# A change to a kernel

A Trainium2 kernel in raw Bass. Each change is traced through the code before it is run; then its result is given, and at the end why.

## The inputs

From the reference program:

~~~python
D_MODEL = 1024
BATCH = 1
SEQ = 256
DEPTH = 2
GRID_W = 64
CTX_LEN = 256
N_MIXERS = 2
NORM_EPS = 1e-6
N_MOD = 6
SSD_D_INNER = 2 * D_MODEL
SSD_HEAD_DIM = 64
SSD_N_HEADS = SSD_D_INNER // SSD_HEAD_DIM
SSD_N_GROUPS = 4
SSD_D_STATE = 128
SSD_CONV = 5
SSD_CHUNK = 128
SSD_CONV_DIM = SSD_D_INNER + 2 * SSD_N_GROUPS * SSD_D_STATE
SSD_IN_DIM = SSD_D_INNER + SSD_CONV_DIM + 2 * SSD_N_HEADS
ATT_HEAD_DIM = 64
ATT_Q_HEADS = D_MODEL // ATT_HEAD_DIM
ATT_KV_HEADS = 4
ATT_GROUP = ATT_Q_HEADS // ATT_KV_HEADS
ATT_Q_BLOCK = 128
ATT_SCALE = ATT_HEAD_DIM ** -0.5
ROPE_THETA = 10000.0
ATT_QKV_DIM = (ATT_Q_HEADS + 2 * ATT_KV_HEADS) * ATT_HEAD_DIM
MOE_GROUPS = 4
MOE_EXPERTS_PER_GROUP = 8
MOE_EXPERTS = MOE_GROUPS * MOE_EXPERTS_PER_GROUP
MOE_TOP_K = 2
MOE_D_FF = D_MODEL // 2
MOE_ROW_BLOCK = 256
N_SSD_LAYERS = (DEPTH + 1) // 2
N_ATT_LAYERS = DEPTH // 2
kernel_name = "hybrid_ssd_gqa_hmoe_dit"
~~~

The reference program's inputs, by name, type and shape:

~~~text
x: float32 [1, 256, 1024]
c: float32 [1, 1024]
ctx: float32 [1, 256, 1024]
c_ctx: float32 [1024]
mod_w: float32 [2, 1024, 6144]
mod_b: float32 [2, 6144]
norm1_g: float32 [2, 1024]
norm2_g: float32 [2, 1024]
ssd_w_in: float32 [1, 1024, 5184]
ssd_conv_w: float32 [1, 5, 3072]
ssd_conv_b: float32 [1, 3072]
ssd_dt_bias: float32 [1, 2, 32]
ssd_a_log: float32 [1, 2, 32]
ssd_d: float32 [1, 32]
ssd_norm_g: float32 [1, 2048]
ssd_w_out: float32 [1, 2048, 1024]
att_w_qkv: float32 [1, 1024, 1536]
att_q_gain: float32 [1, 64]
att_k_gain: float32 [1, 64]
att_w_o: float32 [1, 1024, 1024]
moe_w_group: float32 [2, 1024, 4]
moe_b_group: float32 [2, 4]
moe_w_router: float32 [2, 1024, 32]
moe_b_router: float32 [2, 32]
moe_w_gate: float32 [2, 32, 1024, 512]
moe_w_up: float32 [2, 32, 1024, 512]
moe_w_down: float32 [2, 32, 512, 1024]
~~~

## The kernel

This version passes the check below. Parts that the changes do not touch are left out, as marked.

~~~python
from contextlib import ExitStack
import numpy as np
import concourse.bass as bass
from concourse import mybir
ALU = mybir.AluOpType
ACT = mybir.ActivationFunctionType
AX = mybir.AxisListType.X
F32 = mybir.dt.float32
I32 = mybir.dt.int32
U32 = mybir.dt.uint32
P = 128
D = 1024
KD = D // P
SEQ = 256
NT = 2 * SEQ // P
# ... lines 16 to 19 left out
COLS = 512
MODU = NMOD * D // COLS
MODC = 4 * COLS
MODG = NMOD * D // MODC
DI = 2048
HEADS, HD, GROUPS, NS = 32, 64, 4, 128
HG = HEADS // GROUPS
TAPS = 5
XBC = DI + 2 * GROUPS * NS
NCH = XBC // P
GW = DI // GROUPS
QH, KVH = 16, 4
E, EG, EPG, F = 32, 4, 8, 512
BR = 64
C_ID, C_LE, C_GT, C_GE, C_LT, C_ONE, C_IOTA = (i * P for i in range(7))
# ... lines 35 to 41 left out
C_N = C_PICK + 8
SKIP = 8192
def overflow_blocks(tokens):
    return (2 * tokens - 1) // BR
def consts_array():
# ... lines 47 to 50 left out
    for half, w, r in np.ndindex(2, 2, 2):
        pick[32 * (2 * w + half) + r, half, w, r] = 1
    e = np.broadcast_to(np.arange(E)[None], (P, E))
    half, row = np.divmod(np.arange(P)[:, None], BR)
    to = 2 * (np.arange(E)[None] * BR + row) + half - SKIP
    return np.concatenate([*parts, tok, e, e * BR, np.zeros((P, P)), row, to, pick.reshape(P, 8)], 1).astype(np.float32)
def rope_array():
    half = HD // 2
# ... lines 59 to 64 left out
def hybrid_block(nc, a, out):
    ctx = ExitStack()
    with ctx:
        def sem(name):
            return ctx.enter_context(nc.semaphore(name))
        def sb(name, shape, dt=F32):
            return ctx.enter_context(nc.sbuf_tensor(name, shape, dt))
        def dram(name, shape):
            return nc.dram_tensor(name, shape, F32, kind="Internal").ap()
        RING3 = 3 * SLOT
        mem = sb("mem", [P, RING3 + 38912])
        def region(at, size, pattern=None, parts=P, **dims):
            v = mem[0:parts, at:at + size]
            return v.rearrange(pattern, **dims) if pattern else v
        A0 = RING3
        A_XROW, A_AT, A_BCT, A_Y, A_H, A_WORK = A0, A0 + 8192, A0 + 12288, A0 + 18432, A0 + 26624, A0 + 30720
        ring_at = [0, SLOT, 2 * SLOT, A0, A0 + SLOT, A0 + 2 * SLOT]
        consts = sb("consts", [P, C_N])
        smalls = sb("smalls", [P, 512])
        sm_at = [0]
        def small(size, pattern=None, **dims):
            v = smalls[:, sm_at[0]:sm_at[0] + size]
            sm_at[0] += size
            assert sm_at[0] <= 512
            return v.rearrange(pattern, **dims) if pattern else v
        ident = consts[:, C_ID:C_ID + P]
# ... lines 91 to 96 stand in the diff
        for u in range(XBC // COLS):
            mine, other = (0, 2) if u % 2 == 0 else (2, 0)
# ... lines 99 to 101 left out
        U_EARLY = {unit: n for n, unit in enumerate(early)}
        U_Z = len(early)
        U_WOUT = U_Z + 4
# ... lines 105 to 111 left out
        order6 = [order3[(first6 - U_Z + j) % 3] for j in range(3)] + [3, 4, 5]
        def slot_of(n):
            if n < U_Z:
                return early_slots[n]
            return order3[(n - U_Z) % 3] if n < first6 else order6[(n - first6) % 6]
# ... lines 117 to 126 left out
        z_mm = sem("z_mm")
# ... lines 128 to 155 left out
        def unit(n, pattern="p (k n) -> p k n", **dims):
            dims = dims or {"k": KD}
            at = ring_at[slot_of(n)]
            return mem[:, at:at + SLOT].rearrange(pattern, **dims)
        def unit_wait(eng, n):
            eng.wait_ge(ring_in[slot_of(n)], 16 * use_of[n])
# ... lines 162 to 200 left out
        mhalf = small(4)
# ... lines 202 to 207 left out
        def bc(v, axis, n):
            v = v.unsqueeze(axis)
            return v.to_broadcast([n if i == axis else m for i, m in enumerate(v.shape)])
        def link(dve, ins):
            chain[0] += 1
            ins.then_inc(dve_chain, 1)
            dve.wait_ge(dve_chain, chain[0])
        mrow = region(A_Y, 1024, "p (b n) -> p b n", b=2)
        mbias = region(A_Y + 1024, 1024, "p (b n) -> p b n", b=2)
        NG = 2 * MODG
        mod_zero = sem("mod_zero")
        mod_ev = sem("mod_ev")
# ... lines 220 to 273 left out
        xin = region(A_H, NT * D, "p (t d) -> p t d", t=NT)
        xn = [region(at, 4096, "p (t d) -> p t d", t=NT) for at in (A_Y + 4096, A_WORK)]
        aT = [region(at, 4096, "p (k n) -> p k n", k=KD) for at in (A_AT, A_BCT + 6144)]
# ... lines 277 to 353 left out
        def norm1_pe(pe, l):
            if l:
                pe.wait_ge(moe_out, 1)
            for i in range(8):
                s, kp = divmod(i, 4)
# ... lines 359 to 364 left out
                for kk in range(2):
                    for t in range(2):
                        c = kk * SEQ + t * P
                        tp = nc.tensor.transpose(psum[N1B[i % 6]][:, c:c + P], xn[l][:, 2 * s + t, 2 * kp + kk::KD],
                                                 ident)
                tp.then_inc(n1_tp, 1)
        def mod_cols_pe(pe):
            pe.wait_ge(mod_ev, 1)
            for k in range(KD):
                for half in range(2):
                    mm = nc.tensor.matmul(psum[6][64 * half:64 * half + 64, 4 * k:4 * k + 4], lhsT=mrow[:, 0, k::KD],
# ... lines 376 to 382 stand in the diff
        PADW = SEQ + TAPS - 1
        cin = region(A_WORK, 4 * PADW, "p (b s n) -> p b s n", b=2, s=2)
        cacc = region(A_WORK + 1040, 1024, "p (b n) -> p b n", b=2)
        cxT = region(A_WORK + 2064, 1024, "p (b n) -> p b n", b=2)
        convw = region(A_WORK + 3088, NCH * TAPS, "p (c j) -> p c j", c=NCH)
        convb = region(A_WORK + 3208, NCH)
        wdt = region(A_Y + 3072, KD * 64, "p (k n) -> p k n", k=KD)
        sw_in = sem("sw_in")
        cv_pad = sem("cv_pad")
        cv_in = sem("cv_in")
        cv_out = sem("cv_out")
        cv_silu = sem("cv_silu")
        cv_tp = sem("cv_tp")
        cv_row = sem("cv_row")
        DECAYS_AT = 3
        NROW = 20
        def conv_pe(pe):
            def transposes(c):
                pe.wait_ge(cv_silu, c + 1)
                if c >= 2:
                    pe.wait_ge(cv_row, c - 1)
                for t in range(NT):
                    src = cxT[:, c % 2, t * P:(t + 1) * P] if c < 16 else BT[:, c - 16, t * P:(t + 1) * P]
                    tp = nc.tensor.transpose(psum[4 + c % 2][:, t * P:(t + 1) * P], src, ident)
# ... lines 407 to 410 left out
            for c in range(NCH):
                if c == DECAYS_AT:
                    decay_pe(pe)
                if c % 4 == 0:
                    unit_wait(pe, U_EARLY["xbc", c // 4])
                w = unit(U_EARLY["xbc", c // 4])
                if c >= 2:
                    pe.wait_ge(cv_in, c - 1)
                for k in range(KD):
                    mm = nc.tensor.matmul(psum[c % 2][:, :], lhsT=w[:, k, (c % 4) * P:(c % 4 + 1) * P],
                                          rhs=aT[0][:, k, :], start=(k == 0), stop=(k == KD - 1))
                mm.then_inc(cv_mm, 1)
                if 2 <= c < NROW + 2:
                    transposes(c - 2)
                mod_pe(pe, mod_after(c))
        def conv_act(act):
            act.wait_ge(cv_pad, 2)
# ... lines 428 to 433 stand in the diff
                        act.wait_ge(cv_out, c - 1)
                    nc.scalar.activation(cin[:, c % 2, :, 2:2 + SEQ], psum[c % 2][:, :].rearrange(
                        "p (s n) -> p s n", s=2), ACT.Copy).then_inc(cv_in, 1)
                if 1 <= c < NCH + 1:
                    d = c - 1
                    act.wait_ge(cv_out, d + 1)
                    if 2 <= d < 16:
                        act.wait_ge(cv_tp, d - 1)
                    to = cxT[:, d % 2, :] if d < 16 else BT[:, d - 16, :] if d < 20 else CT[:, d - 20, :]
                    nc.scalar.activation(to, cacc[:, d % 2, :], ACT.Silu, bias=convb[:, d:d + 1]).then_inc(cv_silu, 1)
# ... lines 444 to 450 stand in the diff
            for b in range(2):
                nc.vector.memset(cin[:, b, :, :], 0.0).then_inc(cv_pad, 1)
            dve.wait_ge(sw_in, 16 * 5)
            for c in range(NCH):
                if c == DECAYS_AT:
                    decay_dve(dve)
                dve.wait_ge(cv_in, c + 1)
                if c >= 2:
                    dve.wait_ge(cv_silu, c - 1)
# ... lines 460 to 465 left out
                        link(dve, st)
                st.then_inc(cv_out, 1)
# ... lines 468 to 474 stand in the diff
        dtb = region(A_WORK + 5632, 64)
        alog = region(A_WORK + 5696, 64)
        nega = region(A_WORK + 5760, 64)
        dt_mm = sem("dt_mm")
        dt_x = sem("dt_x")
        dt_u = sem("dt_u")
        dt_w = sem("dt_w")
        dt_l = sem("dt_l")
# ... lines 483 to 488 stand in the diff
            for t in range(NT):
                for k in range(KD):
                    mm = nc.tensor.matmul(psum[7][:, t * 64:(t + 1) * 64], lhsT=aT[0][:, k, t * P:(t + 1) * P],
                                          rhs=wdt[:, k, :], start=(k == 0), stop=(k == KD - 1))
            mm.then_inc(dt_mm, 1)
        def dt_dve(dve):
            x, r, w, m, u, lg = tmp6
            dve.wait_ge(dt_mm, 1)
            link(dve, nc.vector.tensor_tensor(x.rearrange("p (t n) -> p t n", t=NT),
                                              psum[7][:, 0:256].rearrange("p (t n) -> p t n", t=NT),
                                              bc(dtb, 1, NT), ALU.add))
# ... lines 500 to 510 left out
            link(dve, nc.vector.tensor_tensor(w, w, u, ALU.mult))
# ... lines 512 to 520 stand in the diff
        def dt_act(act):
            x, r, w, m, u, lg = tmp6
            act.wait_ge(sw_in, 16 * 5)
            nc.scalar.activation(nega, alog, ACT.Exp).then_inc(dt_u, 1)
            act.wait_ge(dt_x, 1)
            nc.scalar.activation(u, w, ACT.Exp, scale=-1.0).then_inc(dt_u, 1)
            act.wait_ge(dt_w, 1)
            nc.scalar.activation(lg, w, ACT.Ln).then_inc(dt_l, 1)
        def decay_act(act):
            for d in range(2):
                act.wait_ge(ex_mm, d + 1)
                nc.scalar.activation(EX[:, d].rearrange("p t w h -> p (t w h)"), psum[7][:, 0:384],
                                     ACT.Exp).then_inc(ex_ev, 1)
        def decay_pe(pe):
            pe.wait_ge(dt_A, 1)
# ... lines 536 to 562 stand in the diff
        sc_mix = sem("sc_mix")
        sc_y = sem("sc_y")
# ... lines 565 to 700 stand in the diff
        gn_ms = sem("gn_ms")
        gn_rs = sem("gn_rs")
        gn_y = sem("gn_y")
# ... lines 704 to 828 stand in the diff
        mA = region(M0 + 2048, 2048, "p (s d) -> p s d", s=2)
# ... lines 830 to 835 left out
        NR = EG + E
# ... lines 837 to 910 left out
        def norm2_pool(pool, l):
# ... lines 912 to 918 stand in the diff
            mod_wait(pool, NG if l else MODG)
            for s in range(ns):
                pool.dma_start(mA[:, s, :], mod_dram[l, s:s + 1, 4 * D:5 * D].to_broadcast([P, D])).then_inc(n2_in, 16)
                pool.dma_start(mB[:, s, :], mod_dram[l, s:s + 1, 3 * D:4 * D].to_broadcast([P, D])).then_inc(n2_in, 16)
            pool.dma_start(gain2, a["norm2_g"][l:l + 1, :].to_broadcast([P, D])).then_inc(n2_in, 16)
            pool.dma_start(wrt[:, :, 0:EG], a["moe_w_group"][l].rearrange("(p k) n -> p k n", k=KD)).then_inc(n2_in, 16)
            pool.dma_start(wrt[:, :, EG:], a["moe_w_router"][l].rearrange("(p k) n -> p k n", k=KD)).then_inc(n2_in, 16)
            pool.dma_start(brt[:, 0:EG], a["moe_b_group"][l:l + 1, :].to_broadcast([P, EG])).then_inc(n2_in, 16)
            pool.dma_start(brt[:, EG:], a["moe_b_router"][l:l + 1, :].to_broadcast([P, E])).then_inc(n2_in, 16)
            pool.wait_ge(n2_ms, l + 1)
            nc.gpsimd.tensor_tensor(rstd[:, :], ms[:, :], mhalf[:, :], ALU.pow).then_inc(n2_rstd, 1)
            for s in range(ns):
                pool.dma_start(gate2[:, s, :], mod_dram[l, s:s + 1, 5 * D:6 * D].to_broadcast([P, D])).then_inc(n2_g2, 16)
        N2_IN = [16 * 9, 16 * 16]
        def norm2_act(act, l):
            nt, t0 = tiles[l], base_t[l]
            for t in range(nt):
                mixer_done(act, l, t)
                if t == 0 and l == 0:
                    act.wait_ge(gn_tp, 16)
# ... lines 939 to 952 left out
        def norm2_pe(pe, l):
# ... lines 954 to 958 left out
            def logits(t):
# ... lines 960 to 962 left out
                for k in range(KD):
                    mm = nc.tensor.matmul(psum[6][:, t * NR:(t + 1) * NR], lhsT=fT[:, t % 2, k, :], rhs=wrt[:, k, :],
                                          start=(k == 0), stop=(k == KD - 1))
                mm.then_inc(rt_lg, 1)
            for t in range(nt):
                pe.wait_ge(n2_f, t0 + t + 1)
                for half in range(2):
                    if t >= 1:
                        pe.wait_ge((n2_ea, n2_ed)[half], t0 + t)
                    for k in range(4):
                        tp = nc.tensor.transpose(psum[4 + half][:, k * P:(k + 1) * P], frow[:, t % 2, 4 * half + k::KD],
# ... lines 974 to 1113 left out
        HF = F // 2
# ... lines 1115 to 1503 left out
            def turn(i):
                pe.wait_ge(at_p, i + 1)
                if i >= 2:
                    pe.wait_ge(at_pe, i - 1)
                for k in range(NT):
                    tp = nc.tensor.transpose(psum[2 + i % 2][:, k * P:(k + 1) * P], prob[:, i % 2, k * P:(k + 1) * P], ident)
                tp.then_inc(at_pt, 1)
# ... lines 1511 to 1573 left out
        def attn_dve(dve):
# ... lines 1575 to 1614 left out
            def evac(i):
                dve.wait_ge(at_pt, i + 1)
                if i >= 2:
                    dve.wait_ge(at_pv, i - 1)
                V.tensor_copy(probT[:, i % 2].rearrange("p k n -> p (k n)"), psum[2 + i % 2][:, :]).then_inc(at_pe, 1)
# ... lines 1620 to 1637 left out
            for i in range(2 * NTL):
                u, t = divmod(i, NTL)
                cs = slice(u * COLS, (u + 1) * COLS)
# ... lines 1641 to 1666 left out
        def _(sp):
# ... lines 1668 to 1670 left out
            for n in range(U_MOE[0]):
                load_unit(sp, n)
                if n == U_Z + 2:
# ... lines 1674 to 1680 left out
            for t in range(NTL):
                sp.wait_ge(cb_x, NT + t + 1)
                sp.dma_start(out[0, t * P:(t + 1) * P, :], xin[:, t, :]).then_inc(out_st, 16)
            sp.wait_ge(out_st, 16 * NTL)
        @block.gpsimd
        def _(pool):
            pool.dma_start(xin[:, 0:2, :], a["x"][0].rearrange("(t p) d -> p t d", p=P)).then_inc(x_in, 16)
            pool.dma_start(xin[:, 2:4, :], a["ctx"][0].rearrange("(t p) d -> p t d", p=P)).then_inc(x_in, 16)
            pool.dma_start(wdt, a["ssd_w_in"][0, :, DI + XBC:].rearrange("(p k) n -> p k n", k=KD)).then_inc(sw_in, 16)
            pool.dma_start(convw, a["conv_w"]).then_inc(sw_in, 16)
# ... lines 1691 to 1696 stand in the diff
            norm1_pool(pool, 0)
# ... lines 1698 to 1704 stand in the diff
            norm1_rstd_pool(pool, 1)
            attn_pool(pool)
# ... lines 1707 to 1709 left out
        def _(act):
            act.wait_ge(s_c, 32)
            for r in range(2):
                nc.scalar.activation(silu_c[:, :, r], craw[:, r, :], ACT.Silu).then_inc(s_silu_c, 1)
            norm1_square_act(act, 0)
            norm1_act(act, 0)
# ... lines 1716 to 1722 stand in the diff
            norm1_act(act, 1)
            attn_act(act)
# ... lines 1725 to 1727 left out
        def _(pe):
# ... lines 1729 to 1732 left out
            scan_pe(pe)
# ... lines 1734 to 1760 left out
~~~

## The check

Each version is built for the chip and then run in the instruction-level simulator with its race detector on. The run must end, and the outputs must be finite and agree with the reference within bounds. A version can fail by a data race, a semaphore race, a deadlock, NaN or inf, wrong values, a read of memory that it has not written, or a refusal by the build. The simulator fills memory that was never written with NaN and refuses most reads of bytes that still belong to an earlier tile.

## Change 1, to the kernel above

~~~diff
--- before.py
+++ after.py
@@ -91,6 +91,7 @@
         psum = [ctx.enter_context(nc.psum_tensor(f"bank{i}", [P, COLS], F32)) for i in range(8)]
         mod_dram = dram("mod_dram", [2, 2, NMOD * D])
         f_dram = dram("f_dram", [NT * P, D])
+        ac_dram = dram("ac_dram", [2, NT, GROUPS, HG * P])
         MOD_FIRST = 4
         early = [("mod", q) for q in range(MOD_FIRST)]
         early_slots = [1, 2, 0, 1]
@@ -376,7 +377,7 @@
                                           rhs=consts[:, C_PICK + 4 * half:C_PICK + 4 * half + 4], start=True, stop=True,
                                           skip_group_check=True)
             mm.then_inc(n1_mc, 1)
-        xrow = region(A_XROW, 8192, "p (t c) -> p t c", t=NT)
+        xrow = region(A_XROW, 8192, "p (g t c) -> p g t c", g=GROUPS, t=NT)
         BT = region(A_BCT, 2048, "p (g n) -> p g n", g=GROUPS)
         CT = region(A_BCT + 2048, 2048, "p (g n) -> p g n", g=GROUPS)
         Brow = region(A_BCT + 4096, 2048, "p (t g n) -> p t g n", t=NT, g=GROUPS)
@@ -428,6 +429,11 @@
             for c in range(NCH + 3):
                 if c == DECAYS_AT:
                     decay_act(act)
+                if c == DECAYS_AT + 1:
+                    for d in range(2):
+                        act.wait_ge(ex_ac, d + 1)
+                        act.dma_start(ac_dram[d].rearrange("t g (r n) -> (t g r) n", r=HG), acT[:, d, :]).then_inc(
+                            ac_st, 16)
                 if c < NCH:
                     act.wait_ge(cv_mm, c + 1)
                     if c >= 2:
@@ -444,7 +450,7 @@
                 if 3 <= c < NROW + 3:
                     d = c - 3
                     act.wait_ge(cv_tp, d + 1)
-                    to = xrow[:, :, d * P:(d + 1) * P] if d < 16 else Brow[:, :, d - 16, :]
+                    to = xrow[:, d // 4, :, d % 4 * P:(d % 4 + 1) * P] if d < 16 else Brow[:, :, d - 16, :]
                     nc.scalar.activation(to, psum[4 + d % 2][:, :].rearrange("p (t n) -> p t n", t=NT),
                                          ACT.Copy).then_inc(cv_row, 1)
         def conv_dve(dve):
@@ -468,7 +474,9 @@
                 mod_dve(dve, mod_after(c))
         dtT = A_WORK + 6144
         dt = region(dtT, 256, "p (t d h) -> p t d h", t=NT, d=2)
-        dtA = region(dtT + 256, 256, "p (t d h) -> p t d h", t=NT, d=2)
+        dtA = region(dtT + 256, 256, "p (d t h) -> p d t h", t=NT, d=2)
+        negac = region(A_Y + 7168, 256, "p (d t h) -> p d t h", t=NT, d=2)
+        acT = region(A_Y + 7424, 256, "p (d n) -> p d n", d=2)
         EX = region(dtT + 512, 768, "p (d t w h) -> p d t w h", d=2, t=NT, w=3)
         wend = region(dtT + 1280, 256, "p (d t h) -> p d t h", d=2, t=NT)
         tmp6 = [region(A_WORK + 4096 + 256 * i, 256) for i in range(6)]
@@ -483,6 +491,8 @@
         dt_A = sem("dt_A")
         ex_mm = sem("ex_mm")
         ex_ev = sem("ex_ev")
+        ex_ac = sem("ex_ac")
+        ac_st = sem("ac_st")
         wend_ok = sem("wend_ok")
         def dt_pe(pe):
             pe.wait_ge(sw_in, 16 * 5)
@@ -512,9 +522,14 @@
             dtf = dt.rearrange("p t d h -> p (t d h)")
             link(dve, nc.vector.tensor_tensor(dtf, w, r, ALU.add))
             link(dve, nc.vector.tensor_scalar(nega, nega, -1.0, None, ALU.mult))
-            nc.vector.tensor_tensor(dtA.rearrange("p t d h -> p t (d h)"), dt.rearrange("p t d h -> p t (d h)"),
-                                    bc(nega, 1, NT), ALU.mult).then_inc(dt_A, 1)
+            nc.vector.tensor_tensor(dtA.rearrange("p d t h -> p t d h"), dt,
+                                    bc(nega.rearrange("p (d h) -> p d h", d=2), 1, NT), ALU.mult).then_inc(dt_A, 1)
         def decay_dve(dve):
+            for d in range(2):
+                dve.wait_ge(ex_mm, d + 1)
+                rows = psum[7][:, 0:384].rearrange("p (t w h) -> p t w h", t=NT, w=3)
+                nc.vector.tensor_scalar(negac[:, d], rows[:, :, 0, :], -1.0, None, ALU.mult)
+                nc.vector.tensor_copy(acT[:, d, :], psum[7][:, 384:512]).then_inc(ex_ac, 1)
             dve.wait_ge(ex_ev, 2)
             for d in range(2):
                 nc.vector.tensor_tensor(wend[:, d], EX[:, d, :, 1, :], dt[:, :, d, :], ALU.mult).then_inc(wend_ok, 1)
@@ -536,27 +551,45 @@
             for d in range(2):
                 if d:
                     pe.wait_ge(ex_ev, 1)
+                    pe.wait_ge(ex_ac, 1)
                 upto, after = ((C_LE, C_GT), (C_GE, C_LT))[d]
                 for t in range(NT):
                     for w, c in enumerate((upto, after, C_ONE)):
                         at = (t * 3 + w) * HEADS
                         mm = nc.tensor.matmul(psum[7][:, at:at + HEADS], lhsT=consts[:, c:c + P],
-                                              rhs=dtA[:, t, d, :], start=True, stop=True)
+                                              rhs=dtA[:, d, t, :], start=True, stop=True)
+                mm = nc.tensor.matmul(psum[7][:, 384:512], lhsT=dtA[:, d].rearrange("p t h -> p (t h)"),
+                                      rhs=consts[:, upto:upto + P], start=True, stop=True)
                 mm.then_inc(ex_mm, 1)
-        y = region(A_Y, 8192, "p (t c) -> p t c", t=NT)
-        h = region(A_H, 4096, "p (d g n) -> p d g n", d=2, g=GROUPS)
-        RU = region(A_WORK, 2048, "p (b r n) -> p b r n", b=2, r=HG)
-        EB = region(A_WORK + 2048, 2048, "p (b r n) -> p b r n", b=2, r=HG)
+        y = region(A_WORK, 4096, "p (b t n) -> p b t n", b=2, t=NT)
         xdt = region(A_WORK + 4096, 1024, "p (b r n) -> p b r n", b=2, r=HG)
         xw = region(A_WORK + 5120, 1024, "p (b r n) -> p b r n", b=2, r=HG)
-        cbm = sb("cbm", [P, P])
         ytmp = region(A_WORK + 7680, COLS)
+        zs = region(A_Y, 1024, "p (b n) -> p b n", b=2)
+        xd = region(A_Y + 1024, 1024, "p (b r n) -> p b r n", b=2, r=HG)
+        acB = region(A_Y + 2048, 2048, "p (b r n) -> p b r n", b=2, r=HG)
+        EB = region(A_Y + 4096, 2048, "p (b r n) -> p b r n", b=2, r=HG)
+        h = region(A_Y + 6144, 1024, "p (d n) -> p d n", d=2)
+        cbm = region(A_Y + 7680, 512, "p (t d n) -> p t d n", t=2, d=2)
+        yT = region(A_XROW, 8192, "p (c n) -> p c n", c=16)
+        otmp = region(A_WORK + 4096, 1024, "p (b n) -> p b n", b=2)
+        gate1 = region(A_BCT, 2048, "p (s d) -> p s d", s=2)
+        dskip = small(HEADS)
+        ngain = small(16)
+        gss = small(16, "p (g t) -> p g t", g=GROUPS)
+        gms = small(16, "p (g t) -> p g t", g=GROUPS)
+        grs = small(16, "p (g t) -> p g t", g=GROUPS)
         STEPS = [(0, 2), (1, 3), (0, 3), (1, 2), (0, 0), (1, 1), (0, 1), (1, 0)]
-        ITEMS = [(d, t, g, s) for s, (d, t) in enumerate(STEPS) for g in range(GROUPS)]
-        sc_ru = sem("sc_ru")
+        FIRST = (0, 1, 4, 5)
+        SK, NH = len(STEPS), len(STEPS) - 2
+        NI = GROUPS * SK
+        ZT = [3, 2, 1, 0]
+        GATED = {2: 0, 3: 1, 6: 2, 7: 3}
+        sc_in = sem("sc_in")
+        sc_ac = [sem(f"sc_ac{i}") for i in range(2)]
         sc_xdt = sem("sc_xdt")
         sc_xw = sem("sc_xw")
-        sc_seg = sem("sc_seg")
+        sc_xd = sem("sc_xd")
         sc_cb = sem("sc_cb")
         sc_e = sem("sc_e")
         sc_cbm = sem("sc_cbm")
@@ -565,136 +598,7 @@
         sc_st = sem("sc_st")
         sc_yev = sem("sc_yev")
         sc_h = sem("sc_h")
-        NI = len(ITEMS)
-        NST = NI - 2 * GROUPS
-        def heads(v, g):
-            return v[:, g * HG:(g + 1) * HG]
-        def scan_pool(pool):
-            pool.wait_ge(cv_row, NROW)
-            pool.wait_ge(cv_silu, NCH)
-            pool.wait_ge(wend_ok, 2)
-            for i, (d, t, g, s) in enumerate(ITEMS):
-                b = i % 2
-                x_g = xrow[:, t, g * GW:(g + 1) * GW].rearrange("p (r n) -> p r n", r=HG)
-                if i >= 2:
-                    pool.wait_ge(sc_seg, i - 1)
-                tri = (C_LE, C_GE)[d]
-                nc.gpsimd.tensor_tensor(RU[:, b], bc(heads(dtA[:, t, d], g), 2, P), bc(consts[:, tri:tri + P], 1, HG),
-                                        ALU.mult).then_inc(sc_ru, 1)
-                if i >= 2:
-                    pool.wait_ge(sc_y, i - 1)
-                nc.gpsimd.tensor_tensor(xdt[:, b], x_g, bc(heads(dt[:, t, d], g), 2, HD), ALU.mult).then_inc(sc_xdt, 1)
-                if i < NST:
-                    if i >= 2:
-                        pool.wait_ge(sc_st, i - 1)
-                    nc.gpsimd.tensor_tensor(xw[:, b], x_g, bc(heads(wend[:, d, t], g), 2, HD), ALU.mult).then_inc(
-                        sc_xw, 1)
-        def scan_pe(pe):
-            def head(i):
-                d, t, g, s = ITEMS[i]
-                b = i % 2
-                pe.wait_ge(sc_ru, i + 1)
-                if i >= 2:
-                    pe.wait_ge(sc_e, 2 * (i - 1))
-                c = (C_GT, C_LT)[d]
-                for q in range(2):
-                    mm = nc.tensor.matmul(psum[2 * b + q][:, :], lhsT=consts[:, c:c + P],
-                                          rhs=RU[:, b, 4 * q:4 * q + 4, :].rearrange("p r n -> p (r n)"),
-                                          start=True, stop=True)
-                mm.then_inc(sc_seg, 1)
-                if i >= 1:
-                    pe.wait_ge(sc_cbm, i)
-                nc.tensor.matmul(psum[4][:, 0:P], lhsT=BT[:, g, t * P:(t + 1) * P], rhs=CT[:, g, t * P:(t + 1) * P],
-                                 start=True, stop=True).then_inc(sc_cb, 1)
-            pe.wait_ge(cv_silu, NCH)
-            pe.wait_ge(cv_row, NROW)
-            pe.wait_ge(ex_ev, 2)
-            pe.wait_ge(mod_ev, NG)
-            pe.wait_ge(cv_in, NCH)
-            head(0)
-            for i, (d, t, g, s) in enumerate(ITEMS):
-                if i + 1 < NI:
-                    head(i + 1)
-                b = i % 2
-                pe.wait_ge(sc_mix, i + 1)
-                pe.wait_ge(sc_xdt, i + 1)
-                if i >= 1:
-                    pe.wait_ge(sc_yev, i)
-                if s >= 2:
-                    pe.wait_ge(sc_h, i - 8 + 1)
-                    nc.tensor.matmul(psum[6][:, :], lhsT=CT[:, g, t * P:(t + 1) * P], rhs=h[:, d, g, :],
-                                     start=True, stop=True)
-                for r in range(HG):
-                    mm = nc.tensor.matmul(psum[5][:, r * HD:(r + 1) * HD], lhsT=EB[:, b, r, :], rhs=xdt[:, b, r, :],
-                                          start=True, stop=True)
-                mm.then_inc(sc_y, 1)
-                if i < NST:
-                    pe.wait_ge(sc_xw, i + 1)
-                    if i >= 1:
-                        pe.wait_ge(sc_h, i)
-                    nc.tensor.matmul(psum[7][:, :], lhsT=Brow[:, t, g, :],
-                                     rhs=xw[:, b].rearrange("p r n -> p (r n)"), start=True, stop=True).then_inc(
-                        sc_st, 1)
-        def scan_act(act):
-            for i in range(NI):
-                b = i % 2
-                act.wait_ge(sc_seg, i + 1)
-                if i >= 2:
-                    act.wait_ge(sc_y, i - 1)
-                for q in range(2):
-                    nc.scalar.activation(EB[:, b, 4 * q:4 * q + 4, :].rearrange("p r n -> p (r n)"),
-                                         psum[2 * b + q][:, :], ACT.Exp).then_inc(sc_e, 1)
-        def scan_dve(dve):
-            def tail(i):
-                d, t, g, s = ITEMS[i]
-                first = s in (0, 1, 4, 5)
-                y_g = y[:, t, g * GW:(g + 1) * GW]
-                dve.wait_ge(sc_y, i + 1)
-                if s < 2:
-                    nc.vector.tensor_copy(y_g, psum[5][:, :]).then_inc(sc_yev, 1)
-                else:
-                    link(dve, nc.vector.tensor_tensor(ytmp.rearrange("p (r n) -> p r n", r=HG),
-                                                      psum[6][:, :].rearrange("p (r n) -> p r n", r=HG),
-                                                      bc(heads(EX[:, d, t, 0], g), 2, HD), ALU.mult))
-                    nc.vector.tensor_tensor(y_g if first else ytmp, ytmp, psum[5][:, :],
-                                            ALU.add).then_inc(sc_yev, 1)
-                    dve.wait_ge(sc_yev, i + 1)
-                    if not first:
-                        link(dve, nc.vector.tensor_tensor(y_g, y_g, ytmp, ALU.add))
-                if i < NST:
-                    dve.wait_ge(sc_st, i + 1)
-                    if s < 2:
-                        nc.vector.tensor_copy(h[:, d, g, :], psum[7][:, :]).then_inc(sc_h, 1)
-                    else:
-                        hv = h[:, d, g, :].rearrange("p (r n) -> p r n", r=HG)
-                        link(dve, nc.vector.tensor_tensor(hv, hv, bc(heads(EX[:, d, t, 2], g), 2, HD), ALU.mult))
-                        nc.vector.tensor_tensor(h[:, d, g, :], h[:, d, g, :], psum[7][:, :], ALU.add).then_inc(sc_h, 1)
-            for i, (d, t, g, s) in enumerate(ITEMS):
-                b = i % 2
-                dve.wait_ge(sc_cb, i + 1)
-                if i >= 1:
-                    dve.wait_ge(sc_mix, i)
-                m = (C_LE, C_GE)[d]
-                nc.vector.tensor_tensor(cbm[:, :], psum[4][:, 0:P], consts[:, m:m + P], ALU.mult).then_inc(sc_cbm, 1)
-                dve.wait_ge(sc_cbm, i + 1)
-                dve.wait_ge(sc_e, 2 * i + 2)
-                nc.vector.tensor_tensor(EB[:, b], EB[:, b], bc(cbm[:, :], 1, HG), ALU.mult).then_inc(sc_mix, 1)
-                if i >= 1:
-                    tail(i - 1)
-            tail(NI - 1)
-        yT = region(A_XROW, 8192, "p (c n) -> p c n", c=16)
-        zs = region(A_WORK, 1024, "p (b n) -> p b n", b=2)
-        dskip = region(A_WORK + 1024, HEADS)
-        ngain = region(A_WORK + 1056, 16)
-        gss = region(A_WORK + 1072, 16, "p (g t) -> p g t", g=GROUPS)
-        gms = region(A_WORK + 1088, 16, "p (g t) -> p g t", g=GROUPS)
-        grs = region(A_WORK + 1104, 16, "p (g t) -> p g t", g=GROUPS)
-        gjunk = region(A_WORK + 4096, NT * COLS, "p (t n) -> p t n", t=NT)
-        otmp = region(A_WORK + 2048, 1024, "p (b n) -> p b n", b=2)
-        gate1 = region(A_BCT, 2048, "p (s d) -> p s d", s=2)
         fin_in = sem("fin_in")
-        fin_xd = sem("fin_xd")
-        fin_add = sem("fin_add")
         z_silu = sem("z_silu")
         z_mul = sem("z_mul")
         gn_ss = sem("gn_ss")
@@ -704,125 +608,278 @@
         gn_tp = sem("gn_tp")
         gn_T = sem("gn_T")
         m1_x = sem("m1_x")
-        def finish_pool(pool):
-            pool.wait_ge(sc_mix, NI)
-            pool.wait_ge(sc_xdt, NI)
-            pool.dma_start(dskip, a["ssd_d"].to_broadcast([P, HEADS])).then_inc(fin_in, 16)
-            pool.dma_start(ngain, a["norm_cols"]).then_inc(fin_in, 16)
-            pool.wait_ge(fin_in, 32)
-            for t in range(NT):
-                xv = xrow[:, t, :].rearrange("p (r n) -> p r n", r=HEADS)
-                nc.gpsimd.tensor_tensor(xv, xv, bc(dskip, 2, HD), ALU.mult).then_inc(fin_xd, 1)
-            pool.wait_ge(sc_y, NI)
-            pool.wait_ge(sc_h, NST)
-            for s, name in enumerate(("x", "ctx")):
-                pool.dma_start(xin[:, 2 * s:2 * s + 2, :], a[name][0].rearrange("(t p) d -> p t d", p=P)).then_inc(
-                    fin_in, 16)
+        def heads(v, g):
+            return v[:, g * HG:(g + 1) * HG]
+        def firsts(i):
+            g, k = divmod(i, SK)
+            return 4 * g + sum(f < k for f in FIRST)
+        def scan_pool(pool):
+            pool.wait_ge(wend_ok, 2)
+            pool.wait_ge(sc_in, 32)
+            for i in range(NI):
+                g, k = divmod(i, SK)
+                d, t = STEPS[k]
+                b = i % 2
+                if k == 0:
+                    pool.wait_ge(cv_row, 4 * (g + 1))
+                x_g = xrow[:, g, t, :].rearrange("p (r n) -> p r n", r=HG)
+                if i >= 2:
+                    pool.wait_ge(sc_y, i - 1)
+                nc.gpsimd.tensor_tensor(xdt[:, b], x_g, bc(heads(dt[:, t, d], g), 2, HD), ALU.mult).then_inc(sc_xdt, 1)
+                if k < NH:
+                    n = NH * g + k
+                    if n >= 2:
+                        pool.wait_ge(sc_st, n - 1)
+                    nc.gpsimd.tensor_tensor(xw[:, n % 2], x_g, bc(heads(wend[:, d, t], g), 2, HD), ALU.mult).then_inc(
+                        sc_xw, 1)
+                if k in FIRST:
+                    if i >= 4:
+                        pool.wait_ge(sc_yev, i - 3)
+                    nc.gpsimd.tensor_tensor(xd[:, firsts(i) % 2], x_g, bc(heads(dskip, g), 2, HD), ALU.mult).then_inc(
+                        sc_xd, 1)
+                if k == 1 and g:
+                    grs_pool(pool, g - 1)
+            pool.wait_ge(sc_cb, 4 * GROUPS)
+            for s in range(2):
                 pool.dma_start(gate1[:, s, :], mod_dram[0, s:s + 1, 2 * D:3 * D].to_broadcast([P, D])).then_inc(
                     fin_in, 16)
-            for g in range(GROUPS):
-                pool.wait_ge(gn_ms, g + 1)
-                nc.gpsimd.tensor_tensor(grs[:, g, :], gms[:, g, :], mhalf[:, :], ALU.pow).then_inc(gn_rs, 1)
+            grs_pool(pool, GROUPS - 1)
+        def grs_pool(pool, g):
+            pool.wait_ge(gn_ms, g + 1)
+            nc.gpsimd.tensor_tensor(grs[:, g, :], gms[:, g, :], mhalf[:, :], ALU.pow).then_inc(gn_rs, 1)
+        def scan_pe(pe):
+            def gate(n, part):
+                g = n // NT
+                if part == 0:
+                    if n % NT == 0:
+                        unit_wait(pe, U_Z + g)
+                    if n >= 2:
+                        pe.wait_ge(z_silu, n - 1)
+                w = unit(U_Z + g)
+                t = ZT[n % NT]
+                for k in range(4 * part, 4 * part + 4):
+                    mm = nc.tensor.matmul(psum[n % 2][:, :], lhsT=aT[0][:, k, t * P:(t + 1) * P], rhs=w[:, k, :],
+                                          start=(k == 0), stop=(k == KD - 1))
+                if part:
+                    mm.then_inc(z_mm, 1)
+            def cb(i):
+                g, k = divmod(i, SK)
+                t = STEPS[k][1]
+                if k == 0:
+                    pe.wait_ge(cv_silu, 20 + g + 1)
+                n = firsts(i)
+                if n:
+                    pe.wait_ge(sc_cbm, n)
+                nc.tensor.matmul(psum[4][:, 0:P], lhsT=BT[:, g, t * P:(t + 1) * P], rhs=CT[:, g, t * P:(t + 1) * P],
+                                 start=True, stop=True).then_inc(sc_cb, 1)
+            pe.wait_ge(cv_in, NCH)
+            pe.wait_ge(ex_ev, 2)
+            for i in range(NI):
+                g, k = divmod(i, SK)
+                d, t = STEPS[k]
+                b = i % 2
+                if i == 0:
+                    cb(0)
+                gate(i // 2, k % 2)
+                if (i + 1) % SK in FIRST and i + 1 < NI:
+                    cb(i + 1)
+                if i >= 1:
+                    pe.wait_ge(sc_yev, i)
+                if k >= 2:
+                    pe.wait_ge(sc_h, NH * g + k - 1)
+                    nc.tensor.matmul(psum[6][:, :], lhsT=CT[:, g, t * P:(t + 1) * P], rhs=h[:, d, :],
+                                     start=True, stop=True)
+                pe.wait_ge(sc_mix, i + 1)
+                pe.wait_ge(sc_xdt, i + 1)
+                for r in range(HG):
+                    mm = nc.tensor.matmul(psum[5][:, r * HD:(r + 1) * HD], lhsT=EB[:, b, r, :], rhs=xdt[:, b, r, :],
+                                          start=True, stop=True)
+                mm.then_inc(sc_y, 1)
+                if k < NH:
+                    n = NH * g + k
+                    if k == 0:
+                        pe.wait_ge(cv_row, 16 + g + 1)
+                    pe.wait_ge(sc_xw, n + 1)
+                    if n >= 1:
+                        pe.wait_ge(sc_h, n)
+                    nc.tensor.matmul(psum[7][:, :], lhsT=Brow[:, t, g, :],
+                                     rhs=xw[:, n % 2].rearrange("p r n -> p (r n)"), start=True, stop=True).then_inc(
+                        sc_st, 1)
+                if g and k >= 4:
+                    turn(pe, g - 1, k - 4)
+        def turn(pe, g, q):
+            i = 4 * g + q
+            if q == 0:
+                pe.wait_ge(gn_y, NT * (g + 1))
+            if i >= 2:
+                pe.wait_ge(gn_T, i - 1)
+            for t in range(NT):
+                tp = nc.tensor.transpose(psum[2 + i % 2][:, t * P:(t + 1) * P], y[:, g % 2, t, q * P:(q + 1) * P], ident)
+            tp.then_inc(gn_tp, 1)
+        WB = [0, 1, 4, 5, 6, 7, 2, 3]
         def finish_pe(pe):
-            def gate(g):
-                unit_wait(pe, U_Z + g)
-                w = unit(U_Z + g)
-                for t in range(NT):
-                    i = NT * g + t
-                    if i >= 2:
-                        pe.wait_ge(z_silu, i - 1)
-                    for k in range(KD):
-                        mm = nc.tensor.matmul(psum[i % 2][:, :], lhsT=aT[0][:, k, t * P:(t + 1) * P], rhs=w[:, k, :],
-                                              start=(k == 0), stop=(k == KD - 1))
-                    mm.then_inc(z_mm, 1)
-            def turn(g):
-                pe.wait_ge(gn_y, NT * (g + 1))
-                for q in range(4):
-                    i = 4 * g + q
-                    if i >= 2:
-                        pe.wait_ge(gn_T, i - 1)
-                    for t in range(NT):
-                        tp = nc.tensor.transpose(psum[2 + i % 2][:, t * P:(t + 1) * P],
-                                                 y[:, t, g * GW + q * P:g * GW + (q + 1) * P], ident)
-                    tp.then_inc(gn_tp, 1)
-            pe.wait_ge(sc_e, 2 * NI)
-            gate(0)
-            for g in range(GROUPS):
-                if g + 1 < GROUPS:
-                    gate(g + 1)
-                turn(g)
-            pe.wait_ge(gn_T, 16)
-            pe.wait_ge(z_silu, 16)
-            pe.wait_ge(sc_yev, NI)
-            pe.wait_ge(sc_h, NST)
+            pe.wait_ge(z_silu, NT * GROUPS)
+            pe.wait_ge(sc_cbm, 4 * GROUPS)
+            pe.wait_ge(gn_T, 12)
             for n in range(4):
                 half, part = divmod(n, 2)
+                if n == 1:
+                    for q in range(4):
+                        turn(pe, GROUPS - 1, q)
+                    pe.wait_ge(gn_T, 16)
                 unit_wait(pe, U_WOUT + n)
                 w = unit(U_WOUT + n)
                 for t in range(NT):
+                    if n == 0 and t == 3:
+                        pe.wait_ge(sc_yev, NI)
+                    if n == 2 and t == 0:
+                        pe.wait_ge(sc_h, NH * GROUPS)
                     for c in range(8):
-                        mm = nc.tensor.matmul(psum[4 - 4 * half + t][:, :], lhsT=yT[:, 8 * part + c, t * P:(t + 1) * P],
+                        mm = nc.tensor.matmul(psum[WB[4 * half + t]][:, :], lhsT=yT[:, 8 * part + c, t * P:(t + 1) * P],
                                               rhs=w[:, c, :], start=(part == 0 and c == 0), stop=(part == 1 and c == 7))
                     mm.then_inc(wout_mm, 1)
-        def finish_act(act):
-            def square(g):
-                act.wait_ge(z_mul, NT * (g + 1))
-                if g:
-                    act.wait_ge(gn_ss, NT * g)
-                for t in range(NT):
-                    nc.scalar.activation(gjunk[:, t], y[:, t, g * GW:(g + 1) * GW], ACT.Square,
-                                         accum_out=gss[:, g, t:t + 1]).then_inc(gn_ss, 1)
-            def evac(g):
-                for i in range(4 * g, 4 * g + 4):
-                    act.wait_ge(gn_tp, i + 1)
-                    nc.scalar.activation(yT[:, i, :], psum[2 + i % 2][:, :], ACT.Identity,
-                                         scale=ngain[:, i:i + 1]).then_inc(gn_T, 1)
-            act.wait_ge(fin_in, 32)
-            act.wait_ge(sc_mix, NI)
-            act.wait_ge(sc_seg, NI)
-            for g in range(GROUPS):
-                for t in range(NT):
-                    i = NT * g + t
-                    act.wait_ge(z_mm, i + 1)
+        def scan_act(act):
+            def load(i):
+                g, k = divmod(i, SK)
+                d, t = STEPS[k]
+                act.dma_start(acB[:, i % 2].rearrange("p r n -> p (r n)"),
+                              ac_dram[d, t, g:g + 1, :].to_broadcast([P, HG * P])).then_inc(sc_ac[i % 2], 16)
+            def silu(n):
+                act.wait_ge(z_mm, n + 1)
+                if n >= 2:
+                    act.wait_ge(z_mul, n - 1)
+                    act.wait_ge(gn_ss, n - 1)
+                nc.scalar.activation(zs[:, n % 2, :], psum[n % 2][:, :], ACT.Silu).then_inc(z_silu, 1)
+            def square(n):
+                g, t = n // NT, ZT[n % NT]
+                act.wait_ge(z_mul, n + 1)
+                nc.scalar.activation(zs[:, n % 2, :], y[:, g % 2, t, :], ACT.Square,
+                                     accum_out=gss[:, g, t:t + 1]).then_inc(gn_ss, 1)
+            def evac(i):
+                g = i // 4
+                act.wait_ge(sc_xdt, SK * (g + 1))
+                act.wait_ge(sc_xw, NH * (g + 1))
+                act.wait_ge(sc_xd, 4 * (g + 1))
+                act.wait_ge(gn_tp, i + 1)
+                nc.scalar.activation(yT[:, i, :], psum[2 + i % 2][:, :], ACT.Identity,
+                                     scale=ngain[:, i:i + 1]).then_inc(gn_T, 1)
+            act.wait_ge(ac_st, 32)
+            act.wait_ge(cv_tp, 16)
+            act.wait_ge(sc_in, 32)
+            act.wait_ge(dt_mm, 1)
+            for i in range(2):
+                load(i)
+            for i in range(NI + 3):
+                g, k = divmod(i, SK)
+                if i < NI:
+                    d, t = STEPS[k]
+                    b = i % 2
+                    act.wait_ge(sc_ac[b], 16 * (i // 2 + 1))
                     if i >= 2:
-                        act.wait_ge(z_mul, i - 1)
-                    nc.scalar.activation(zs[:, i % 2, :], psum[i % 2][:, :], ACT.Silu).then_inc(z_silu, 1)
-                if g == 0:
-                    act.wait_ge(fin_add, NT)
-                square(g)
-                if g >= 1:
-                    evac(g - 1)
-            evac(GROUPS - 1)
-        def finish_dve(dve):
-            for t in range(NT):
-                dve.wait_ge(fin_xd, t + 1)
-                nc.vector.tensor_tensor(y[:, t, :], y[:, t, :], xrow[:, t, :], ALU.add).then_inc(fin_add, 1)
-            dve.wait_ge(fin_add, NT)
-            def mul(g):
-                for t in range(NT):
-                    i = NT * g + t
-                    dve.wait_ge(z_silu, i + 1)
-                    y_g = y[:, t, g * GW:(g + 1) * GW]
-                    nc.vector.tensor_tensor(y_g, y_g, zs[:, i % 2, :], ALU.mult).then_inc(z_mul, 1)
-            def norm(g):
+                        act.wait_ge(sc_y, i - 1)
+                    for r in range(HG):
+                        hd = g * HG + r
+                        ex = nc.scalar.activation(EB[:, b, r, :], acB[:, b, r, :], ACT.Exp,
+                                                  bias=negac[:, d, t, hd:hd + 1])
+                    ex.then_inc(sc_e, 1)
+                    if i + 2 < NI:
+                        act.wait_ge(sc_e, i + 1)
+                        load(i + 2)
+                if i >= 2 and i % 2 == 0 and i // 2 - 1 < NT * GROUPS:
+                    silu(i // 2 - 1)
+                for kk, j in GATED.items():
+                    if i >= kk + 3 and (i - kk - 3) % SK == 0:
+                        square(4 * ((i - kk - 3) // SK) + j)
+                if g and k in (6, 7):
+                    evac(4 * (g - 1) + k - 6)
+                if g >= 2 and k in (0, 1):
+                    evac(4 * (g - 2) + k + 2)
+            for i in range(12, 16):
+                evac(i)
+        def scan_dve(dve):
+            def masks(i):
+                k = i % SK
+                n = firsts(i)
+                tb = STEPS[k][1] % 2
+                dve.wait_ge(sc_cb, n + 1)
+                if i >= 2:
+                    dve.wait_ge(sc_mix, i)
+                for d, m in enumerate((C_LE, C_GE)):
+                    op = nc.vector.tensor_tensor(cbm[:, tb, d, :], psum[4][:, 0:P], consts[:, m:m + P], ALU.mult)
+                op.then_inc(sc_cbm, 1)
+                dve.wait_ge(sc_cbm, n + 1)
+            def mix(i):
+                d, t = STEPS[i % SK]
+                b = i % 2
+                if i % SK in FIRST:
+                    masks(i)
+                dve.wait_ge(sc_e, i + 1)
+                nc.vector.scalar_tensor_tensor(EB[:, b], EB[:, b], 1.0, bc(cbm[:, t % 2, d, :], 1, HG), ALU.min,
+                                               ALU.mult).then_inc(sc_mix, 1)
+            def tail(i):
+                g, k = divmod(i, SK)
+                d, t = STEPS[k]
+                y_g = y[:, g % 2, t, :]
+                n = firsts(i)
+                if k in FIRST and g >= 2:
+                    dve.wait_ge(gn_tp, 4 * (g - 1))
+                dve.wait_ge(sc_y, i + 1)
+                if k < 2:
+                    dve.wait_ge(sc_xd, n + 1)
+                    nc.vector.tensor_tensor(y_g, psum[5][:, :], xd[:, n % 2].rearrange("p r n -> p (r n)"),
+                                            ALU.add).then_inc(sc_yev, 1)
+                else:
+                    link(dve, nc.vector.tensor_tensor(ytmp.rearrange("p (r n) -> p r n", r=HG),
+                                                      psum[6][:, :].rearrange("p (r n) -> p r n", r=HG),
+                                                      bc(heads(EX[:, d, t, 0], g), 2, HD), ALU.mult))
+                    if k in FIRST:
+                        link(dve, nc.vector.tensor_tensor(ytmp, ytmp, psum[5][:, :], ALU.add))
+                        dve.wait_ge(sc_xd, n + 1)
+                        nc.vector.tensor_tensor(y_g, ytmp, xd[:, n % 2].rearrange("p r n -> p (r n)"),
+                                                ALU.add).then_inc(sc_yev, 1)
+                    else:
+                        nc.vector.tensor_tensor(ytmp, ytmp, psum[5][:, :], ALU.add).then_inc(sc_yev, 1)
+                        dve.wait_ge(sc_yev, i + 1)
+                        link(dve, nc.vector.tensor_tensor(y_g, y_g, ytmp, ALU.add))
+                if k < NH:
+                    dve.wait_ge(sc_st, NH * g + k + 1)
+                    if k < 2:
+                        nc.vector.tensor_copy(h[:, d, :], psum[7][:, :]).then_inc(sc_h, 1)
+                    else:
+                        hv = h[:, d, :].rearrange("p (r n) -> p r n", r=HG)
+                        link(dve, nc.vector.tensor_tensor(hv, hv, bc(heads(EX[:, d, t, 2], g), 2, HD), ALU.mult))
+                        nc.vector.tensor_tensor(h[:, d, :], h[:, d, :], psum[7][:, :], ALU.add).then_inc(sc_h, 1)
+                if k in GATED:
+                    n = 4 * g + GATED[k]
+                    dve.wait_ge(z_silu, n + 1)
+                    nc.vector.tensor_tensor(y_g, y_g, zs[:, n % 2, :], ALU.mult).then_inc(z_mul, 1)
+            def mean(g):
                 dve.wait_ge(gn_ss, NT * (g + 1))
                 nc.vector.tensor_scalar(gms[:, g, :], gss[:, g, :], 1.0 / GW, EPS, ALU.mult, ALU.add).then_inc(gn_ms, 1)
+            def norm(g):
                 dve.wait_ge(gn_rs, g + 1)
                 for t in range(NT):
-                    y_g = y[:, t, g * GW:(g + 1) * GW]
+                    y_g = y[:, g % 2, t, :]
                     nc.vector.tensor_scalar(y_g, y_g, grs[:, g, t:t + 1], None, ALU.mult).then_inc(gn_y, 1)
-            mul(0)
-            for g in range(GROUPS):
-                norm(g)
-                if g + 1 < GROUPS:
-                    mul(g + 1)
-            dve.wait_ge(fin_in, 16 * 6)
+            mix(0)
+            for i in range(NI):
+                g, k = divmod(i, SK)
+                if i + 1 < NI:
+                    mix(i + 1)
+                tail(i)
+                if g and k == 1:
+                    mean(g - 1)
+                if g and k == 2:
+                    norm(g - 1)
+            mean(GROUPS - 1)
+            norm(GROUPS - 1)
+        def finish_dve(dve):
+            dve.wait_ge(fin_in, 32)
             for i in range(2 * NT):
                 half, t = divmod(i, NT)
                 cs = slice(half * COLS, (half + 1) * COLS)
                 dve.wait_ge(wout_mm, 2 * NT * half + NT + t + 1)
-                link(dve, nc.vector.tensor_tensor(otmp[:, i % 2, :], psum[4 - 4 * half + t][:, :], gate1[:, t // 2, cs],
-                                                  ALU.mult))
+                link(dve, nc.vector.tensor_tensor(otmp[:, i % 2, :], psum[WB[i]][:, :], gate1[:, t // 2, cs], ALU.mult))
                 nc.vector.tensor_tensor(xin[:, t, cs], xin[:, t, cs], otmp[:, i % 2, :], ALU.add).then_inc(m1_x, 1)
         M0 = A_BCT
         gate2 = region(M0, 2048, "p (s d) -> p s d", s=2)
@@ -912,7 +969,7 @@
             ns = (2, 1)[l]
             if l == 0:
                 pool.wait_ge(sc_y, NI)
-                pool.wait_ge(sc_st, NST)
+                pool.wait_ge(sc_st, NH * GROUPS)
                 pool.wait_ge(gn_tp, 16)
             else:
                 pool.wait_ge(at_otp, 4)
@@ -1691,6 +1748,8 @@
             pool.dma_start(convb, a["conv_b"]).then_inc(sw_in, 16)
             for v, name in ((dtb, "ssd_dt_bias"), (alog, "ssd_a_log")):
                 pool.dma_start(v, a[name].rearrange("a d h -> a (d h)").to_broadcast([P, 64])).then_inc(sw_in, 16)
+            pool.dma_start(dskip, a["ssd_d"].to_broadcast([P, HEADS])).then_inc(sc_in, 16)
+            pool.dma_start(ngain, a["norm_cols"]).then_inc(sc_in, 16)
             pool.wait_ge(mod_zero, 1)
             for g in range(2):
                 mod_bias_pool(pool, g)
@@ -1698,7 +1757,6 @@
             norm1_rstd_pool(pool, 0)
             mod_pool(pool)
             scan_pool(pool)
-            finish_pool(pool)
             norm2_pool(pool, 0)
             moe_pool(pool, 0)
             norm1_pool(pool, 1)
@@ -1716,7 +1774,6 @@
             dt_act(act)
             conv_act(act)
             scan_act(act)
-            finish_act(act)
             norm2_act(act, 0)
             moe_act(act, 0)
             norm1_square_act(act, 1)
~~~

### Trace

1. Hunks in order.
- `ac_dram` [2, 4, 4, 1024] is added.
- `xrow` becomes group-major; `conv_act` writes it with `d // 4`, `d % 4`.
- `conv_act` stores `acT` to `ac_dram` at c = 4, waits `ex_ac`, increments `ac_st`.
- `dtA` becomes (d t h); new `negac` at A_Y+7168, `acT` at A_Y+7424; new semaphores `ex_ac`, `ac_st`.
- `dt_dve` writes `dtA` through a permuted view.
- `decay_dve` now reads `psum[7]` into `negac` and `acT`.
- `decay_pe` waits `ex_ac` and adds a matmul into `psum[7][:, 384:512]`.
- New scan layout: `y` at A_WORK; `zs`, `xd`, `acB`, `EB`, `h`, `cbm` inside A_Y.
- Scan and finish are fused; `finish_pool` and `finish_act` go, along with the reload of `xin`; banks follow `WB`.
- `norm2_pool` waits `sc_st` 24.
- `dskip` and `ngain` load early on `sc_in`.

2. Bank 7 in the decay stage. The producer is `decay_pe`, whose last matmul carries `mm.then_inc(ex_mm, 1)`. For d = 0, ScalarE runs `act.wait_ge(ex_mm, d + 1)` and then reads `psum[7][:, 0:384]` with Exp. VectorE now runs `dve.wait_ge(ex_mm, d + 1)`, then `tensor_scalar(negac[:, d], rows[:, :, 0, :], ...)` and `tensor_copy(acT[:, d, :], psum[7][:, 384:512])`. All three reads cover partitions 0 to 127 of bank 7.

3. Is either reader ordered behind the other? In `decay_dve` the wait `dve.wait_ge(ex_ev, 2)` stands after the new loop, so it does not precede the reads. `decay_act` has no wait on `ex_ac`; ScalarE waits on `ex_ac` only at `c == DECAYS_AT + 1`, after both Exp instructions.

4. Does an indirect chain order them? At c = 3, VectorE arrives after `cv_in` 3 and `cv_silu` 1. ScalarE arrives after `cv_mm` 3 and `cv_out` 2. Neither count depends on the other engine's decay instruction. Both engines can sit on `ex_mm >= 1` and be released by the same increment. For d = 1, TensorE waits on `ex_ev` 1 and `ex_ac` 1, which protects its overwrite of the bank. Both readers are then released together again by `ex_mm` reaching 2.

5. What does that overlap do? The Trainium skill, "PSUM — Partial Sum Buffer", states that two engines on one bank and quadrant at once collide. A ScalarE read against a VectorE read counts, even on disjoint columns, and the readers mostly get wrong data. In the passing version only ScalarE read bank 7 here, and `wend` took its input from `EX` in SBUF. The new VectorE reads form an unordered pair with the Exp on every schedule, at c = 3 of the convolution. This is a PSUM bank conflict.

6. The added matmul. `lhsT=dtA[:, d]` as (t h) is 128 by 128, and the output is 128 columns ending at column 512, inside the bank. Its `start=True` clears written-bits only, and each of the twelve earlier matmuls is a complete group, so their data stays. Row index t·32+h equals (t g r), matching the `ac_dram` view of 128 rows by 128.

7. `negac` has no increment of its own. ScalarE reads it as bias after `ac_st` 32, which follows `ex_ac` 2, carried by the next VectorE instruction, the copy. The Trainium skill calls VectorE's queue strict FIFO, which supports that the later increment covers the earlier write's completion, but it does not state this outright. This stays open as a second possible race, met only in the scan.

8. `negac` and `acT` occupy A_Y+7168 to 7680, inside `xn[0]` (A_Y+4096 to 8192). Their writes follow `ex_mm`, which follows `dt_A`, `dt_mm` and the matmuls on `aT[0]`. The lines that tie `aT[0]` to the norm transposes are left out.

9. The store at c = 4. `ex_ac` 1 and 2 come from `decay_dve`, which needs `ex_mm` 2, hence `ex_ev` 1 from ScalarE at c = 3 and `ex_ac` 1 from VectorE itself. No cycle forms. Two DMAs share `ac_st`, and the sole printed wait is for the full 32, so no partial count is consumed.

10. `acB` loads. `load(0)` and `load(1)` use separate semaphores `sc_ac[0]`, `sc_ac[1]`. Trip i waits 16·(i//2+1): 16, 16, 32, and 256 at i = 31. `load(i + 2)` follows `act.wait_ge(sc_e, i + 1)`. `acB` covers A_Y+2048 to 4096 and overlaps `wdt` at A_Y+3072; `act.wait_ge(dt_mm, 1)` closes that overlap.

11. The Exp argument `acB + negac` is positive on the masked side of the triangle and may overflow to inf in `EB`. `ALU.min` with 1.0 comes before the multiply by `cbm`, so the mixed value is finite. A transient inf in `EB` is possible, later than step 5.

12. Removed waits in `scan_pe`: `mod_ev` NG, `cv_row` 20, `cv_silu` 24. `cb(0)` writes bank 4 after `cv_in` 24, `ex_ev` 2 and `cv_silu` 21. Bank 4 last held the transposes for d = 18, read by ScalarE at c = 21 with `cv_row` 19. `cv_in` 24 and `cv_silu` 21 come from later ScalarE instructions or the same trip's earlier one, so the cover is by queue position only. `xd` at A_Y+1024 overlays `mbias` and `zs` overlays `mrow`; `scan_pool` writes `xd` with no `mod_ev` wait of its own, and the `mod_pool` lines that might supply one are left out.

13. `y` at A_WORK to A_WORK+4096 overlays `cin`, `cacc`, `cxT`, `convw`, `convb`. The first write, `tail(0)`, goes to t = 2, offsets 1024 to 1536, over `cacc`. It follows `sc_y` 1, then `sc_mix` 1, then `sc_e` 1, which ScalarE issues after its whole convolution loop. The last Silu reading `cacc` is ordered before it only by ScalarE's queue, since `cb(0)` waits for `cv_silu` 21, not 24.

14. Counts. `firsts` gives 0, 1, 2, 2, 2, 3, 4, 4 for k = 0 to 7, and 16 masks in total, matching `sc_cbm` 16 and `sc_cb` 16. `sc_st` and `sc_h` reach 6·4 = 24. `fin_in` now has two DMAs, matching the wait for 32. The gates number 16, and the `silu` condition yields n = 0 to 15 by i = 32. `xin` at A_H is no longer overwritten, since `h` moved into A_Y, so dropping the reload is consistent.

15. Ranking. The unordered ScalarE and VectorE reads of bank 7 in step 5 are structural, present for both values of d, and come at c = 3 of the convolution, before any scan instruction. The open points in steps 7, 12 and 13 are later and of the same class. The transient inf of step 11 is later still and only possible. The forecast is a data race, first as a PSUM conflict on `psum[7]`.

Verdict before the run: it fails with a data race (chance of passing: 14 in 100).

### Result

The version failed with a data race.

~~~text
PsumBankConflict: PSUM bank conflict (core 0): Activation READ(bank7) and the earlier DVE READ(bank7) both use PSUM bank 7, partitions 0-31, and nothing orders them: the earlier instruction is DVE instruction #52 and engine Activation is only synchronized with DVE instructions through #45.
Prior Instruction I-145 : DVE TensorCopy out=[dt.float32@mem_set+38144:[[51200, 128], [1, 128]]] in=[dt.float32@bank7_set+384:[[512, 128], [1, 128]]]  update:S[ex_ac]++1
Current Instruction I-3094 : ACT Activation wait:S[ex_mm]>=1 out=[dt.float32@mem_set+49664:[[51200, 128], [1, 384]]] in=[dt.float32@bank7_set:[[512, 128], [1, 384]], 0, 1, 0] func=ActivationFunctionType.Exp  update:S[ex_ev]++1
~~~

## Trying a fix

Steps 2 to 5 found this. The prior TensorCopy (I-145) is the `acT` copy, columns 384 to 511; the current Activation (I-3094), released by `ex_mm` 1, is the d = 0 Exp. `decay_dve` must wait for `ex_ev` d + 1 before both of its bank 7 reads.

~~~diff
--- before.py
+++ after.py
@@ -528,4 +528,5 @@
             for d in range(2):
                 dve.wait_ge(ex_mm, d + 1)
+                dve.wait_ge(ex_ev, d + 1)
                 rows = psum[7][:, 0:384].rearrange("p (t w h) -> p t w h", t=NT, w=3)
                 nc.vector.tensor_scalar(negac[:, d], rows[:, :, 0, :], -1.0, None, ALU.mult)
~~~

Each Exp completes before VectorE reads bank 7, and TensorE still waits for `ex_ev` 1 and `ex_ac` 1 before refilling it, so ScalarE's second Exp follows VectorE's first copy. No cycle forms: ScalarE asks for `ex_ac` only after both Exps. The fused scan has never run; its printed counts close, and `cv_in` 24 covers bank 4. Reuse of `mrow` and `mbias` still rests on left-out lines, which is the main remaining risk. Chance of passing: 77 in 100.

The patched version produced NaN or inf.

~~~text
NonfiniteError: dt.float32@mem_set+32768:[[51200, 128], [1, 128]]_acted has 5522 nonfinite elements, 33.70361328125%
~~~

### A second try, on top of the first

The first try's fault is gone: the message has moved into the scan, and the fault it hid is step 11's. Offset 32768 is `acB[:, 0, 0, :]`: `acT` is at 38144, so A_Y is 30720, and `acB` starts at A_Y + 2048. The label `_acted` likely means the activation's result. Its 5522 elements are 33.7 percent of 128 x 128 and not whole rows of 128, which fits the far part of the masked triangle, where `acB + negac` is large and positive and Exp overflows. `ALU.min` comes too late, because Exp's own result is already inf. The argument must be held to at most 0 before Exp. Relu of `ac - acB`, then Exp with scale -1.0, gives exp(min(acB - ac, 0)). The column must therefore keep its positive sign, and the second activation must wait for the first.

~~~diff
--- before.py
+++ after.py
@@ -476,5 +476,5 @@
         dt = region(dtT, 256, "p (t d h) -> p t d h", t=NT, d=2)
         dtA = region(dtT + 256, 256, "p (d t h) -> p d t h", t=NT, d=2)
-        negac = region(A_Y + 7168, 256, "p (d t h) -> p d t h", t=NT, d=2)
+        accol = region(A_Y + 7168, 256, "p (d t h) -> p d t h", t=NT, d=2)
         acT = region(A_Y + 7424, 256, "p (d n) -> p d n", d=2)
         EX = region(dtT + 512, 768, "p (d t w h) -> p d t w h", d=2, t=NT, w=3)
@@ -530,5 +530,5 @@
                 dve.wait_ge(ex_ev, d + 1)
                 rows = psum[7][:, 0:384].rearrange("p (t w h) -> p t w h", t=NT, w=3)
-                nc.vector.tensor_scalar(negac[:, d], rows[:, :, 0, :], -1.0, None, ALU.mult)
+                nc.vector.tensor_copy(accol[:, d], rows[:, :, 0, :])
                 nc.vector.tensor_copy(acT[:, d, :], psum[7][:, 384:512]).then_inc(ex_ac, 1)
             dve.wait_ge(ex_ev, 2)
@@ -594,4 +594,5 @@
         sc_cb = sem("sc_cb")
         sc_e = sem("sc_e")
+        sc_rl = sem("sc_rl")
         sc_cbm = sem("sc_cbm")
         sc_mix = sem("sc_mix")
@@ -781,7 +782,10 @@
                     for r in range(HG):
                         hd = g * HG + r
-                        ex = nc.scalar.activation(EB[:, b, r, :], acB[:, b, r, :], ACT.Exp,
-                                                  bias=negac[:, d, t, hd:hd + 1])
-                    ex.then_inc(sc_e, 1)
+                        rl = nc.scalar.activation(EB[:, b, r, :], acB[:, b, r, :], ACT.Relu, scale=-1.0,
+                                                  bias=accol[:, d, t, hd:hd + 1])
+                    rl.then_inc(sc_rl, 1)
+                    act.wait_ge(sc_rl, i + 1)
+                    eb = EB[:, b].rearrange("p r n -> p (r n)")
+                    nc.scalar.activation(eb, eb, ACT.Exp, scale=-1.0).then_inc(sc_e, 1)
                     if i + 2 < NI:
                         act.wait_ge(sc_e, i + 1)
~~~

Exp now sees only arguments of at most 0, so it stays within 0 to 1, and unmasked values are unchanged up to rounding. `sc_rl` reaches i + 1 once per trip and orders the in-place pair; `sc_e` still counts one per trip and follows the last read of `acB`. No wait on another engine is added. The risks are Relu with a column bias in the simulator, and later scan stages that the stop kept from running. Chance of passing: 77 in 100.

The patched version passed the check.

The run confirms both repairs together: the bank 7 pair is ordered, and no reported activation is nonfinite; the patched version was not run on a chip. It cures both faults that the check reported. For the second, `ALU.min` had already made the mixed value finite, so the second try makes Exp's own result finite and leaves the mixed value the same up to rounding. The first forecast's "main remaining risk" was wrong: that guess rested on left-out lines, and step 11's overflow came instead. `load(i + 2)` still waits for `sc_e`, though `sc_rl` would already cover the last read of `acB`. In `decay_dve` the waits on `ex_mm` and for `ex_ev` 2 are now redundant.

## Why change 1 failed

The Trainium skill, "PSUM — Partial Sum Buffer", decides the first fault: two engines on one bank and quadrant at once collide, reads against reads and disjoint columns included. Before the change the Exp was the only reader of bank 7 at this stage. On a chip, an overlap in time would raise a collision error and likely corrupt the reads (not run).

The second fault falls under the check's own rule, which the run applied to an activation's result and not only to the outputs. The old scan fed Exp with `RU`, whose terms are `dtA` times mask entries, summed through a second mask; `dtA` carries the sign of `nega`, so no argument was positive. The change takes differences of cumulative sums over the full square instead, and these are positive where the mask is zero. `ALU.min` made the mixed value finite, but only after Exp.

The trace in hindsight. Steps 3 to 5 decided the first fault, and step 11 foresaw the second. Step 15 is false in calling that inf "later still": Exp for item 0 precedes `tail(0)`, the write of step 13. Step 13 is false in "offsets 1024 to 1536, over `cacc`": `cin` spans 4·260 = 1040 elements, so offsets 1024 to 1040 lie in `cin` and `cacc` begins at 1040. Steps 8 and 12 rested on left-out lines. The patched version keeps step 7's pattern, since the copy into `accol` carries no increment; the simulator accepted it, which settles nothing for the chip. The overlaps of steps 12 and 13 were not reported in the passing run.

To carry over. When a change adds a second engine's read of a PSUM bank, check that one of the two reads is ordered, directly or through other engines, after the other's completion, unless they touch different quadrants. Two readers released by the same matmul increment can collide within a bank and quadrant, even on disjoint columns. Where an Exp's argument can grow large enough to overflow and its own result must be finite, bound the argument before the Exp, since a clamp after it leaves the inf in that result.
